# A change to a kernel

A Trainium2 kernel in raw Bass. Each change is traced through the code before it is run; then its result is given, and at the end why.

## The inputs

From the reference program:

~~~python
D_MODEL = 1024
BATCH = 1
SEQ = 512
DEPTH = 4
N_MIXERS = 3
N_A_LAYERS = (DEPTH + 2) // 3
N_B_LAYERS = (DEPTH + 1) // 3
N_C_LAYERS = DEPTH // 3
HEAD_DIM = 64
EPS = 1e-6
A_GROUPS = ((128, 1), (512, 4), (2048, 16))
A_N_GROUPS = len(A_GROUPS)
A_HEADS = 8
A_BLOCK = 128
A_IN = 3 * A_N_GROUPS * A_HEADS * HEAD_DIM
A_OUT = A_HEADS * HEAD_DIM
B_HEADS = 16
B_KV_HEADS = 4
B_IDX_HEADS = 8
B_IDX_DIM = 64
B_TOPK_MAX = 256
B_BLOCK = 128
B_SPLITS = (B_HEADS * HEAD_DIM, B_KV_HEADS * HEAD_DIM, B_KV_HEADS * HEAD_DIM,
            B_IDX_HEADS * B_IDX_DIM, B_IDX_DIM, B_IDX_HEADS)
B_IN = sum(B_SPLITS)
B_OUT = B_HEADS * HEAD_DIM
C_HEADS = 8
C_KDIM = 128
C_VDIM = 128
C_CONV = 4
C_CHUNK = 64
C_CONV_CH = 2 * C_HEADS * C_KDIM + C_HEADS * C_VDIM
C_SPLITS = (C_CONV_CH, C_HEADS * C_VDIM, C_HEADS, C_HEADS)
C_IN = sum(C_SPLITS)
C_OUT = C_HEADS * C_VDIM
D_FF = 4 * D_MODEL
NUM_BUCKETS = 32
MAX_DISTANCE = 2048
A_BIAS_COLS = A_N_GROUPS * A_HEADS
def setup_inputs(seed: int = 0) -> dict:
    key = jax.random.key(seed)
    ks = jax.random.split(key, 21)
    def nrm(k, shape, scale):
        return jax.random.normal(k, shape, jnp.float32) * scale
    def gain(k, shape):
        return 1.0 + 0.05 * jax.random.normal(k, shape, jnp.float32)
    dt = jnp.exp(jax.random.uniform(ks[20], (N_C_LAYERS, C_HEADS), jnp.float32, math.log(1e-3), math.log(1e-1)))
    return {
        'x': nrm(ks[0], (BATCH, SEQ, D_MODEL), 1.0),
        'rel_bias': nrm(ks[1], (NUM_BUCKETS, N_BIAS_COLS), 0.5),
        'norm_mix': gain(ks[2], (DEPTH, D_MODEL)),
        'norm_mlp': gain(ks[3], (DEPTH, D_MODEL)),
        'mlp_w1': nrm(ks[4], (DEPTH, D_MODEL, D_FF), D_MODEL ** -0.5),
        'mlp_w2': nrm(ks[5], (DEPTH, D_FF, D_MODEL), D_FF ** -0.5),
        'a_w_in': nrm(ks[6], (N_A_LAYERS, D_MODEL, A_IN), D_MODEL ** -0.5),
        'a_q_gain': gain(ks[7], (N_A_LAYERS, HEAD_DIM)),
        'a_k_gain': gain(ks[8], (N_A_LAYERS, HEAD_DIM)),
        'a_w_out': nrm(ks[9], (N_A_LAYERS, A_OUT, D_MODEL), A_OUT ** -0.5),
        'b_w_in': nrm(ks[10], (N_B_LAYERS, D_MODEL, B_IN), D_MODEL ** -0.5),
        'b_q_gain': gain(ks[11], (N_B_LAYERS, HEAD_DIM)),
        'b_k_gain': gain(ks[12], (N_B_LAYERS, HEAD_DIM)),
        'b_w_out': nrm(ks[13], (N_B_LAYERS, B_OUT, D_MODEL), B_OUT ** -0.5),
        'c_w_in': nrm(ks[14], (N_C_LAYERS, D_MODEL, C_IN), D_MODEL ** -0.5),
        'c_conv_w': nrm(ks[15], (N_C_LAYERS, C_CONV, C_CONV_CH), C_CONV ** -0.5),
        'c_a_log': jnp.log(jax.random.uniform(ks[16], (N_C_LAYERS, C_HEADS), jnp.float32, 1.0, 16.0)),
        'c_dt_bias': jnp.log(jnp.expm1(dt)),
        'c_o_gain': gain(ks[17], (N_C_LAYERS, C_VDIM)),
        'c_w_out': nrm(ks[18], (N_C_LAYERS, C_OUT, D_MODEL), C_OUT ** -0.5),
    }
def setup_inputs(seed=0):
    import zlib
    import numpy as np
    out = dict(_drawn_inputs(seed))
    spreads = {}
    factors = {'a_q_gain': 4.203, 'a_k_gain': 4.045, 'b_q_gain': 8.0, 'b_k_gain': 8.0, 'c_o_gain': 3.905}
    for name, (base, spread) in spreads.items():
        noise = np.random.default_rng([zlib.crc32(name.encode()), seed]).standard_normal(out[name].shape)
        drawn = base * np.exp(spread * noise) if base else spread * noise
        out[name] = __import__('jax').numpy.asarray(drawn.astype(out[name].dtype))
    for name, factor in factors.items():
        out[name] = (out[name] * factor).astype(out[name].dtype)
    return out
~~~

## The kernel

This version passes the check below. Parts that the changes do not touch are left out, as marked.

~~~python
import math
from contextlib import ExitStack
import concourse.bass as bass
import numpy as np
from concourse import mybir
F32 = mybir.dt.float32
F32R = mybir.dt.float32r
ALU = mybir.AluOpType
ACT = mybir.ActivationFunctionType
AX = mybir.AxisListType
P = 128
TOK = 512
NB = TOK // P
# ... lines 14 to 52 left out
LEVELS = 7
NMASK = M_LEVEL + LEVELS
# ... lines 55 to 76 left out
def trunk(nc, x_in, rel_bias, params, c_gates, masks, bucket_rows, bias_mask, mlp_w1, mlp_w2,
# ... lines 78 to 92 left out
    with ExitStack() as ctx:
# ... lines 94 to 128 left out
        bank = [ctx.enter_context(nc.psum_tensor(f"bank{k}", [P, TOK], F32)) for k in range(8)]
# ... lines 130 to 172 left out
        kk_done, kv_turned, kv_scaled = sem("kk_done"), sem("kv_turned"), sem("kv_scaled")
        level0_done, qkd_done = sem("level0_done"), sem("qkd_done")
        at_raw, at_done, atl_done = sem("at_raw"), sem("at_done"), sem("atl_done")
        u_done, t_turned, t_init, t_done = sem("u_done"), sem("t_turned"), sem("t_init"), sem("t_done")
        w_done, w_copied, tw_done = sem("w_done"), sem("w_copied"), sem("tw_done")
# ... lines 178 to 240 left out
        bw_row = part(TOK)
        brelu = [bpt[k // 2][:, k % 2, :] for k in range(6)]
        fresh()
        gc_row, beta_row = part(TOK), part(TOK)
        head_sel = part(C_HEADS * P).rearrange("p (h n) -> p h n", h=C_HEADS)
        cmask = part((NMASK - M_DECAY) * P).rearrange("p (k n) -> p k n", n=P)
        gate_in = part(2)
        neg_a = part(1)
        def cols():
            return part(NB * C_HEADS).rearrange("p (c h) -> p c h", c=NB)
        gc_col, beta_col, g_last, e_last, k_decay, beta_g = (cols() for _ in range(6))
        cx = [part(TOK) for _ in range(2)]
        cy = [[part(TOK) for _ in range(3)] for _ in range(2)]
        cg = [part(TOK) for _ in range(2)]
        cth = [part(TOK) for _ in range(2)]
        csq, ors, on = sq, em, ss
        crs = [part(TOK) for _ in range(2)]
        def four():
            return part(TOK).rearrange("p (c n) -> p c n", c=NB)
        qn, kn, qe, grow, decay, qkd, at = (four() for _ in range(7))
        atl = [four() for _ in range(3)]
        Tm, Um, Wm = four(), four(), four()
        v_beta, k_beta, k_dec, wt = four(), four(), four(), four()
        vn = [part(P) for _ in range(2)]
        state = part(P)
        m_decay, m_last = cmask[:, 0, :], cmask[:, 1, :]
        m_level = [cmask[:, 2 + k, :] for k in range(LEVELS)]
        gz, ge, gu, gl_, gd, gr = (m.rearrange("p c n -> p (c n)")[0:C_HEADS, :] for m in (*atl, Tm, Um, Wm))
        def by_block(m):
            return m.rearrange("p (b n) -> p b n", b=NB)
        def reversed_blocks(m):
            return by_block(m)[:, :, ::-1]
        INDEX_AT = {(0, z): 2 * z for z in range(4)}
        INDEX_AT.update({(2 + z // 2, 2 * (z % 2)): 8 + 2 * z for z in range(4)})
        INDEX_AT.update({(6 + z // 2, 2 * (z % 2)): 16 + 2 * z for z in range(4)})
        ROUNDS = TOPK // 8
        def on_pe(m):
            return m % 2 == 1 and KINDS[layers[m // 2]] == 0
        def ss_before(m):
            return 7 * sum(not on_pe(k) for k in range(m))
        def summed_before(m):
            return 7 * sum(on_pe(k) for k in range(m))
        def norm_gain(m):
            return (G_MIX if m % 2 == 0 else G_MLP) + CT * layers[m // 2]
        def flat(m):
            return m.rearrange("p c n -> p (c n)")
        def bk4(k):
            return bank[k][:].rearrange("p (c n) -> p c n", c=NB)
# ... lines 289 to 294 stand in the diff
        FILL_W = {k: 38 + 7 * k - 4 for k in range(1, LEVELS)}
        FILL_TW = {k: 38 + 7 * k for k in range(1, LEVELS)}
        mem = {0: dict(sq=[asq], rs=ars), 1: dict(sq=bsq, rs=brs)}
        def b_unit(u):
            f, z = divmod(u, NB)
            return f, z, B_ORDER[z]
        def b_masked(u):
            f, z, _ = b_unit(u)
            return 3 * f + (0, None, 1, 2)[z]
        def b_stat(f, k):
            o = 24 * (f % 2) + 8 * k
            return bstat[:, o:o + 8]
        def b_fill(s):
            first, share = B_EARLY
            return max(0, share * (s - first)), max(0, min(96, share * (s - first + 1)))
        def b_ended(i, s):
            lo, hi = b_fill(s)
            tiles = [(n, t) for n in (chunk_at["bo", i, 0], chunk_at["bo", i, 1]) for t in range(tile0[n], tile0[n + 1])]
            return [x for k, x in enumerate(tiles) if lo < 12 * k + 12 <= hi]
        first_a = {i: A_UNITS * sum(KINDS[j] == 0 for j in layers if j < i) for i in layers}
        first_pair = {i: first_a[i] // A_PAIR_UNITS for i in layers}
        def out_chunk(i):
            return chunk_at[({0: "ao", 1: "bo", 2: "out"}[KINDS[i]], i, {0: 1, 1: 2, 2: 0}[KINDS[i]])]
        def q_base(kind):
            return min(q_first[i] for i in layers if KINDS[i] == kind)
        def a_blocks(u):
            return 1 if u % A_PAIR_UNITS == 0 else 2
        def a_near(u):
            return u % A_PAIR_UNITS < NB
        def a_stat(f, k):
            o = 80 * (f % 2) + 16 * k
            return astat[:, o:o + 16]
        def a_share(G):
            total = 24 * 6 * (A_PAIRS - 1)
            return min(total, total * G // A_FILL), min(total, total * (G + 1) // A_FILL)
        def a_tiles(i):
            return [(k, chunk_at["aqk", i, k], tile0[chunk_at["aqk", i, k]] + j)
                    for k in range(3, 3 * A_PAIRS) for j in range(2)]
        def a_ended(i, G):
            lo, hi = a_share(G)
            return [x for j, x in enumerate(a_tiles(i)) if lo < 24 * j + 24 <= hi] if G >= 0 else []
        def a_q(i, k, n, t):
            return q_first[i] + 2 * k + t - tile0[n]
        def a_qk_tile(k, j):
            return aq[k // 3 % 2][2 * (k % 3) + j]
        def by_class(m):
            return m.rearrange("p (j r) -> p r j", r=NB)
        def tanh_index(h, k):
            if k == 3:
                return 4 * h + 3 + (3 if h + 1 < C_HEADS else 0)
# ... lines 345 to 429 left out
        def _(pool):
            def split(n, value=None):
# ... lines 432 to 434 left out
                for c in range(0, CT, 2):
                    k = slice(c, c + 2)
                    ins = nc.gpsimd.tensor_tensor(w_lo[s][:, k, :], raw[s][:, k, :], w_hi[s][:, k, :].bitcast(F32),
                                                  ALU.subtract)
# ... lines 439 to 464 left out
                        split_ahead(chunk_at["aqk", i, k // 2])
                for v in range(6):
                    if v == 0:
                        qk_scale(0, Q + 5, aq[0][5])
                    split_ahead(chunk_at["av", i, v])
                for s in range(A_UNITS + 4):
                    if 1 <= s <= A_UNITS:
                        weights_scaled(s - 1)
                    part(2 * s)
                    part(2 * s + 1)
            def mixer_b(i):
                n0, Q = first_chunk["bkw", i], q_first[i]
                def masked(u):
                    f, z, b = b_unit(u)
                    t, n = b_masked(u), P * (b + 1)
                    pool.wait_ge(bbias_loaded[f % 2], 32 * (f // 2 + 1))
                    pool.wait_ge(mask_ready, 4 - b)
                    if t >= 2:
                        pool.wait_ge(l_done, 2 * (4 * ((t - 2) // 3) + (0, 2, 3)[(t - 2) % 3] + 1))
                    nc.gpsimd.tensor_tensor(btm[t % 2][:, :, 0:n], bbias[f % 2][:, :, TOK - n:TOK],
                                            score[b].unsqueeze(1).to_broadcast([P, 2, n]), ALU.add).then_inc(tm_done, 1)
                pool.wait_ge(copied, copy_first[i] + 1)
                pool.wait_ge(rs_done, 2 * list(layers).index(i) + 1)
                nc.gpsimd.tensor_tensor(bki, bki, rs, ALU.mult).then_inc(ki_ready, 1)
                for k in range(4):
                    split_ahead(n0 + k)
                dst = bk + bq
                for k in range(10):
                    if k:
                        qk_scale(1, Q + k - 1, dst[k - 1])
                    if k % 2:
                        split_ahead(n0 + 4 + k // 2)
                qk_scale(1, Q + 9, dst[9])
                for u in range(B_UNITS):
                    f, z, b = b_unit(u)
                    if b:
                        masked(u)
                    for n in (chunk_at["bo", i, 0], chunk_at["bo", i, 1]):
                        if u >= 2 and any(t + 1 == tile0[n + 1] for _, t in b_ended(i, u - 2)):
                            split_ahead(n)
                for s in range(B_UNITS - 2, B_UNITS + 4):
                    for n in (chunk_at["bo", i, 0], chunk_at["bo", i, 1]):
                        if any(t + 1 == tile0[n + 1] for _, t in b_ended(i, s)):
                            split_ahead(n)
            def mixer_c(i):
                n0 = first_chunk["cab", i]
                for k in range(3):
                    split_ahead(n0 + k)
                for h in range(C_HEADS):
# ... lines 514 to 520 stand in the diff
                        split_ahead(n0 + 3 + 2 * h)
                        split_ahead(n0 + 4 + 2 * h)
            nc.gpsimd.memset(eps_col[:], EPS).then_inc(scaled, 1)
            nc.gpsimd.memset(eps2_col[:], EPS * EPS).then_inc(scaled, 1)
            for n in range(2):
                split(n)
            for i in layers:
                (mixer_a, mixer_b, mixer_c)[KINDS[i]](i)
                if KINDS[i] == 0:
                    for k in range(2):
                        split_ahead(chunk_at["ao", i, k])
                elif KINDS[i] == 1:
                    for k in (2, 3):
                        split_ahead(chunk_at["bo", i, k])
                else:
                    for k in range(4):
                        split_ahead(first_chunk["out", i] + k)
                n = first_chunk["mlp", i]
                with pool.Fori(0, QUARTERS - 1) as q:
                    for k in range(8):
                        split(n + k, q * 8 + (n + k + 3))
                for k in range(8):
                    split_ahead(n + 8 * (QUARTERS - 1) + k)
        @block.scalar
        def _(act):
            def rounding(n, raw_v=None, lin_v=None):
                s = n % 2
                raw_v = raw_value[n] if raw_v is None else raw_v
                lin_v = tile0[max(n - 1, 0)] if lin_v is None else lin_v
                act.wait_ge(raw_loaded[s], raw_v)
                if not isinstance(lin_v, int) or lin_v > 0:
                    act.wait_ge(lin_done, lin_v)
                nc.scalar.activation(w_hi[s][:], raw[s][:], ACT.Copy).then_inc(w_hi_done, 1)
            def round_ahead(m):
                if m + 2 < N:
                    rounding(m + 2)
            def prepare(m, c, x0):
                act.wait_ge(x_added, x0 + c + 1)
                gain = norm_gain(m) + c
                nc.scalar.activation(h_hi[:, c, :], x[:, c, :], ACT.Copy, scale=par[:, gain:gain + 1]).then_inc(hh_done, 1)
                if c >= 2 and on_pe(m):
                    act.wait_ge(sq_summed, summed_before(m) + c - 1)
                elif c >= 2:
                    act.wait_ge(ss_added, ss_before(m) + max(1, c - 2))
                nc.scalar.activation(sq[c % 2], x[:, c, :], ACT.Square).then_inc(sq_done, 1)
            def norm(m, kind):
                act.wait_ge(norm_sum, m + 1)
                attention = kind in (0, 1)
                if attention:
# ... lines 570 to 590 left out
            def hidden(j, g):
# ... lines 592 to 596 left out
                nc.scalar.activation(g_hi[:, j, :], gsq[j % 2], ACT.Copy).then_inc(gh_done, 1)
# ... lines 598 to 619 left out
            def copy_tile(t, dst, src, **kw):
                act.wait_ge(lin_done, t + 1)
                nc.scalar.activation(dst, src, ACT.Copy, **kw).then_inc(copied, 1)
# ... lines 623 to 626 left out
            def qk_tile(kind, t, Q, dst, gain, query):
# ... lines 628 to 637 left out
                nc.scalar.activation(blocks(dst), src, ACT.Copy, scale=par[:, gain:gain + 1]).then_inc(q_evac, 1)
            def values(t, c, dst, far=False):
                act.wait_ge(lin_done, t + 1)
                for z in range(2):
                    b = 2 * (t % 2) + z
                    r = b + (NB if far else 0)
                    ins = nc.scalar.activation(dst[:, b, c:c + CW], lin_bank[t % 2][:, CW * z:CW * z + CW], ACT.Copy,
# ... lines 645 to 662 left out
            def mixer_a(li, i):
# ... lines 664 to 673 left out
                def group_values(g):
                    n = chunk_at["av", i, 2 * g + 1]
                    for b in range(NB):
                        act.wait_ge(lin_done, tile0[n] + b // 2 + 1)
                        r = b + (NB if g else 0)
                        nc.scalar.activation(av[:, b, TOK * g:TOK * g + TOK], bank[2 + b][:], ACT.Copy,
# ... lines 680 to 707 left out
                for s in range(A_UNITS + 6):
# ... lines 709 to 723 left out
                    if 2 <= s < A_UNITS + 2 and s - 2 >= 3 * A_PAIR_UNITS:
# ... lines 725 to 727 left out
                        nc.scalar.activation(apt[u % 3], bank[4 + u % 2][:], ACT.Copy).then_inc(at_copied, 1)
                    part(2 * s + 1)
                    if z == 4 and f:
                        act.wait_ge(ay_done, F0 + f)
                        nc.scalar.activation(g_hi[:, f - 1, :], o_near[(f - 1) % 2], ACT.Copy).then_inc(yh_done, 1)
                round_ahead(chunk_at["ao", i, 0])
            def mixer_b(li, i):
# ... lines 735 to 758 left out
                def copy_turned(u):
# ... lines 760 to 763 left out
                    nc.scalar.activation(bpt[u % 3][:, 0, 0:n], bank[4][:, 0:n], ACT.Copy).then_inc(pt_copied[0], 1)
# ... lines 765 to 771 left out
                for k in range(4):
# ... lines 773 to 775 left out
                    if k == 0:
                        act.wait_ge(iw_turned, 1)
                        nc.scalar.activation(bw.rearrange("p b n -> p (b n)"), bank[4][:, 0:NB * B_IDX],
                                             ACT.Copy).then_inc(iw_ready, 1)
# ... lines 780 to 795 left out
                for s in range(B_UNITS + 6):
# ... lines 797 to 803 left out
                    if z == 2 and f:
                        act.wait_ge(rinv_spread, f)
                        act.wait_ge(y_done, f - 1) if f > 1 else act.wait_ge(qk_ready, Q + 10)
                        nc.scalar.activation(brs, stat_bank[:], ACT.Copy).then_inc(rinv_copied, 1)
                    if z == 3 and f:
                        act.wait_ge(y_done, f)
                        nc.scalar.activation(g_hi[:, f - 1, :], byf, ACT.Copy).then_inc(yh_done, 1)
# ... lines 811 to 825 left out
            def mixer_c(li, i):
# ... lines 827 to 830 left out
                act.dma_start(gate_in[C8, :], c_gates).then_inc(cmask_loaded, 16)
                round_ahead(n0)
                act.wait_ge(copied, copy_first[i] + 1)
                nc.scalar.activation(beta_row[C8, :], beta_row[C8, :], ACT.Tanh, scale=0.5).then_inc(gate_exp, 1)
                act.wait_ge(cmask_loaded, 32)
                act.wait_ge(gate_z, 1)
                nc.scalar.activation(ge, gz, ACT.Abs).then_inc(gate_exp, 1)
                act.wait_ge(gate_exp, 2)
                nc.scalar.activation(ge, ge, ACT.Exp, scale=-1.0).then_inc(gate_exp, 1)
                nc.scalar.activation(neg_a[C8, :], gate_in[C8, 0:1], ACT.Exp).then_inc(gate_exp, 1)
                act.wait_ge(gate_ln, 1)
                nc.scalar.activation(gl_, gu, ACT.Ln).then_inc(gate_exp, 1)
                round_ahead(n1)
                act.wait_ge(cols_turned, 1)
                nc.scalar.activation(flat(gc_col), bank[2][:, 0:32], ACT.Copy).then_inc(cols_copied, 1)
                nc.scalar.activation(flat(beta_col), bank[3][:, 0:32], ACT.Copy).then_inc(cols_copied, 1)
                act.wait_ge(cols_copied, 2)
                nc.scalar.activation(beta_g, gc_col, ACT.Exp).then_inc(col_exp, 1)
                act.wait_ge(last_spread, 1)
                nc.scalar.activation(flat(e_last), bank[4][:, 0:32], ACT.Exp).then_inc(col_exp, 1)
                c_tanh(i, [(0, 0), (0, 1), (0, 2)])
                act.wait_ge(col_exp, 3)
                nc.scalar.activation(k_decay, k_decay, ACT.Exp).then_inc(col_exp, 1)
                act.preload_act_table_set("natural_log_exp_and_others")
                def squares(h):
                    if h >= 2:
                        act.wait_ge(osum_done, h - 1)
                    for k in range(2):
                        act.wait_ge(silu_done, tanh_index(h, k) + 1)
                        nc.scalar.activation(csq[k], cy[h % 2][k], ACT.Square).then_inc(csq_done, 1)
                def logs(h):
                    for k in range(2):
                        act.wait_ge(csum_done, 2 * h + k + 1)
                        nc.scalar.activation(crs[k], bank[3 + k][:], ACT.Ln, bias=eps_col[:]).then_inc(cln_done, 1)
                def norms(h):
                    for k in range(2):
                        act.wait_ge(cln_done, 2 * h + k + 1)
                        nc.scalar.activation(crs[k], crs[k], ACT.Exp, scale=-0.5).then_inc(crs_done, 1)
                squares(0)
                logs(0)
                norms(0)
                round_ahead(n1 + 1)
                for h in range(C_HEADS):
                    nxt = h + 1 < C_HEADS
                    act.wait_ge(rows_spread, h + 1)
                    nc.scalar.activation(grow, bk4(2), ACT.Exp).then_inc(grow_done, 1)
                    act.wait_ge(age_done, h + 1)
                    nc.scalar.activation(decay, decay, ACT.Exp).then_inc(decay_done, 1)
# ... lines 879 to 886 stand in the diff
                        c_tanh(i, [(h + 1, 0), (h + 1, 1)])
                    act.wait_ge(wt_done, h + 1)
                    nc.scalar.activation(wt, bk4(4), ACT.Copy, scale=-1.0).then_inc(wt_copied, 1)
                    for c in range(NB):
                        act.wait_ge(vn_done, 4 * h + c + 1)
                        nc.scalar.activation(vn[c % 2], bk4(5)[:, c, :], ACT.Copy).then_inc(vn_copied, 1)
                        if c == 0:
                            c_tanh(i, ([(h + 1, 2)] if nxt else []) + [(h, 3)])
                        if c == 1:
                            if nxt:
                                squares(h + 1)
                            act.preload_act_table_set("natural_log_exp_and_others")
                        if c == 2 and nxt:
                            logs(h + 1)
                        if c == 3 and nxt:
                            norms(h + 1)
                    act.wait_ge(o_done, h + 1)
                    nc.scalar.activation(csq[0], bank[2][:], ACT.Square).then_inc(osq_done, 1)
                    act.wait_ge(osum_done, h + 1)
                    nc.scalar.activation(ors, bank[3][:], ACT.Ln, bias=eps_col[:], scale=1.0 / P).then_inc(oln_done, 1)
                    act.wait_ge(oln_done, h + 1)
                    nc.scalar.activation(ors, ors, ACT.Exp, scale=-0.5).then_inc(ors_done, 1)
                    act.wait_ge(y32_done, h + 1)
                    nc.scalar.activation(g_hi[:, h, :], on, ACT.Copy).then_inc(yh_done, 1)
                    if nxt:
                        round_ahead(n1 + 2 * h + 3)
            act.dma_start(par[:], params).then_inc(const_loaded, 16)
            act.dma_start(bucket_sb[0:BUCKETS, :], bucket_rows).then_inc(const_loaded, 16)
            act.dma_start(rb_in[0:BUCKETS, :], rel_bias).then_inc(const_loaded, 16)
            act.dma_start(bmask_sb[0:BIAS_COLS, :], bias_mask).then_inc(const_loaded, 16)
            act.preload_act_table_set("natural_log_exp_and_others")
            act.wait_ge(const_loaded, 80)
            nc.scalar.activation(par[:, G_AQ:G_AQ + 2], par[:, G_AQ:G_AQ + 2], ACT.Copy, scale=-HD ** -0.5).then_inc(scaled, 1)
            nc.scalar.activation(par[:, G_BQ:G_BQ + 1], par[:, G_BQ:G_BQ + 1], ACT.Copy, scale=-HD ** -0.5).then_inc(scaled, 1)
            nc.scalar.activation(par[:, G_CONV:NPARAM], par[:, G_CONV:NPARAM], ACT.Copy, scale=0.5).then_inc(scaled, 1)
            act.wait_ge(scaled, 5)
            act.wait_ge(bias_added, 1)
            nc.scalar.dma_start(bias_dram, bias_rows[0:BIAS_COLS, :]).then_inc(bias_saved, 16)
            for c in range(CT):
                prepare(0, c, 0)
                if c in (3, 7):
                    rounding(c // 4)
            act.wait_ge(bias_saved, 16)
            for li, i in enumerate(layers):
                norm(2 * li, KINDS[i])
                (mixer_a, mixer_b, mixer_c)[KINDS[i]](li, i)
                n0 = out_chunk(i)
                residual(n0, added(li, True) - CT, 2 * li + 1)
# ... lines 935 to 937 left out
        def _(dve):
# ... lines 939 to 945 left out
            def low_x(m, c):
                gain = norm_gain(m) + c
                dve.wait_ge(hh_done, 8 * m + c + 1)
                nc.vector.scalar_tensor_tensor(h_lo[:, c, :], x[:, c, :], par[:, gain:gain + 1],
                                               h_hi[:, c, :].bitcast(F32), ALU.mult, ALU.subtract).then_inc(hl_done, 1)
# ... lines 951 to 961 left out
            def hidden(t, g):
                for j in range(8):
# ... lines 964 to 969 left out
                    nc.vector.tensor_tensor(g_lo[:, j, :], gsq[j % 2], g_hi[:, j, :].bitcast(F32),
                                            ALU.subtract).then_inc(gl_done, 1)
# ... lines 972 to 997 left out
            def mixer_a(li, i):
# ... lines 999 to 1026 left out
                def sums(f):
                    dve.wait_ge(aln_done, F0 + f + 1)
                    nm, ln, lse = a_stat(f, 0), a_stat(f, 3), a_stat(f, 4)
                    nc.vector.tensor_tensor(lse[:, 0:8], ln[:, 0:8], nm[:, 0:8], ALU.subtract)
                    nc.vector.tensor_tensor(lse[:, 8:16], nm[:, 8:16], ln[:, 8:16], ALU.subtract).then_inc(alse_done, 1)
# ... lines 1032 to 1036 left out
                def mixed(f):
                    near, far, M = o_near[f % 2], o_far[f % 2], 2 * (F0 + f)
                    dve.wait_ge(ao_done, U0 + 8 * f + 8)
                    nc.vector.tensor_tensor(near, near, far, ALU.subtract).then_inc(amix_step, 1)
# ... lines 1041 to 1045 left out
                def low(f):
                    dve.wait_ge(yh_done, y_first[i] + f + 1)
                    nc.vector.tensor_tensor(g_lo[:, f, :], o_near[f % 2], g_hi[:, f, :].bitcast(F32),
                                            ALU.subtract).then_inc(yl_done, 1)
# ... lines 1050 to 1086 left out
            def mixer_b(li, i):
# ... lines 1088 to 1150 left out
                def low(f):
                    dve.wait_ge(yh_done, y_first[i] + f + 1)
                    nc.vector.tensor_tensor(g_lo[:, f, :], byf, g_hi[:, f, :].bitcast(F32), ALU.subtract).then_inc(yl_done, 1)
# ... lines 1154 to 1211 left out
            def c_gates_steps(i):
# ... lines 1213 to 1231 left out
                link(nc.vector.tensor_scalar(gd, gu, 1.0, None, ALU.subtract))
# ... lines 1233 to 1246 left out
            def mixer_c(li, i):
# ... lines 1248 to 1254 left out
                conv_steps(i, 0, 2, range(4))
                silu(0, 1)
                c_copy(i, 0, 3)
                silu(0, 2)
                dve.wait_ge(col_exp, 1)
                nc.vector.tensor_tensor(beta_g, beta_g, beta_col, ALU.mult)
                dve.wait_ge(last_spread, 1)
                dve.wait_ge(col_exp, 2)
                nc.vector.tensor_tensor(k_decay, bank[4][:, 0:32].rearrange("p (c h) -> p c h", c=NB), gc_col,
                                        ALU.subtract).then_inc(col_exp, 1)
                def normed(h):
                    dve.wait_ge(crs_done, 2 * h + 2)
                    nc.vector.scalar_tensor_tensor(flat(qn), cy[h % 2][0], float(P) ** -0.5, crs[0], ALU.mult, ALU.mult)
                    nc.vector.tensor_tensor(flat(kn), cy[h % 2][1], crs[1], ALU.mult).then_inc(qkn_done, 1)
                def keys_scaled(h):
                    dve.wait_ge(kv_turned, h + 1)
                    nc.vector.tensor_tensor(v_beta, bk4(5), spread(beta_col, h), ALU.mult)
                    nc.vector.tensor_tensor(k_beta, bk4(4), spread(beta_g, h), ALU.mult)
                    if h == 0:
                        dve.wait_ge(col_exp, 4)
                    nc.vector.tensor_tensor(k_dec, bk4(4), spread(k_decay, h), ALU.mult).then_inc(kv_scaled, 1)
                def spread(col, h):
                    return col[:, :, h:h + 1].to_broadcast([P, NB, P])
                beside = {1: ((0, (0, 1, 2)),), 2: ((1, None), (0, (3,))), 3: ((1, (0, 1)),), 4: ((1, (2, 3)),),
                          5: ((2, None), (2, (0,))), 6: ((2, (1, 2, 3)),)}
                normed(0)
                keys_scaled(0)
                for h in range(C_HEADS):
                    nxt = h + 1 < C_HEADS
                    dve.wait_ge(grow_done, h + 1)
                    for c in range(NB):
                        ins = nc.vector.scalar_tensor_tensor(decay[:, c, :], bk4(2)[:, c, :], gc_col[:, c, h:h + 1],
                                                             m_decay, ALU.subtract, ALU.add)
                    ins.then_inc(age_done, 1)
                    dve.wait_ge(qkn_done, h + 1)
                    nc.vector.tensor_tensor(qe, qn, grow, ALU.mult)
                    dve.wait_ge(kk_done, h + 1)
                    dve.wait_ge(decay_done, h + 1)
                    nc.vector.tensor_tensor(at, bk4(6), decay, ALU.mult).then_inc(at_raw, 1)
                    dve.wait_ge(at_raw, h + 1)
                    nc.vector.tensor_tensor(at, at, bk4(3), ALU.mult).then_inc(at_done, 1)
                    dve.wait_ge(at_done, h + 1)
                    nc.vector.tensor_tensor(Um, at, m_level[0].unsqueeze(1).to_broadcast([P, NB, P]),
                                            ALU.mult).then_inc(level0_done, 1)
                    dve.wait_ge(level0_done, h + 1)
                    nc.vector.tensor_tensor(Um, ident.unsqueeze(1).to_broadcast([P, NB, P]), Um,
                                            ALU.subtract).then_inc(u_done, 1)
                    nc.vector.tensor_tensor(qkd, bk4(7), decay, ALU.mult).then_inc(qkd_done, 1)
# ... lines 1303 to 1314 stand in the diff
                            else:
                                conv_steps(i, h + 1, tile, steps)
                    if nxt:
                        silu(h + 1, 0)
                        silu(h + 1, 1)
                    for c in range(NB - 1):
                        dve.wait_ge(ds_done, 3 * h + c + 1)
                        src = bank[6 + c % 2][:, 0:P]
                        if c == 0:
                            nc.vector.tensor_copy(state, src).then_inc(state_done, 1)
                            if nxt:
                                silu(h + 1, 2)
                            silu(h, 3)
                        else:
                            nc.vector.scalar_tensor_tensor(state, state, e_last[:, c, h:h + 1], src, ALU.mult,
                                                           ALU.add).then_inc(state_done, 1)
                    if nxt:
                        normed(h + 1)
                    dve.wait_ge(ors_done, h + 1)
                    nc.vector.scalar_tensor_tensor(on, bank[2][:], par[:, G_CO:G_CO + 1], ors, ALU.mult,
                                                   ALU.mult).then_inc(on_done, 1)
                    dve.wait_ge(on_done, h + 1)
                    dve.wait_ge(silu_done, tanh_index(h, 3) + 1)
                    nc.vector.tensor_tensor(on, on, cg[h % 2], ALU.mult).then_inc(y32_done, 1)
                    if nxt:
                        keys_scaled(h + 1)
                    dve.wait_ge(yh_done, y_first[i] + h + 1)
                    nc.vector.tensor_tensor(g_lo[:, h, :], on, g_hi[:, h, :].bitcast(F32), ALU.subtract).then_inc(yl_done, 1)
                    if nxt:
                        c_copy(i, h + 1, 3)
            dve.wait_ge(bias_mm, 1)
            for k in range(3):
                a, z = TOK * k, min(RW, TOK * k + TOK)
                ins = nc.vector.tensor_tensor(bias_rows[0:BIAS_COLS, a:z], bank[(2, 3, 6)[k]][0:BIAS_COLS, 0:z - a],
                                              bmask_sb[0:BIAS_COLS, a:z], ALU.add)
            ins.then_inc(bias_added, 1)
            for c in range(CT):
                dve.wait_ge(x_turned, c + 1)
                nc.vector.tensor_copy(x[:, c, :], bank[4 + c % 2][:]).then_inc(x_added, 1)
                if c:
                    dve.wait_ge(x_added, c)
                    low_x(0, c - 1)
                    sum_square(0, c - 1)
            dve.wait_ge(x_added, CT)
            low_x(0, CT - 1)
            sum_square(0, CT - 1)
            for li, i in enumerate(layers):
                (mixer_a, mixer_b, mixer_c)[KINDS[i]](li, i)
# ... lines 1363 to 1371 left out
        def _(pe):
# ... lines 1373 to 1730 left out
            def in_halves(out, lhsT, rhs, start, stop):
                for z in (0, HD):
                    mm = nc.tensor.matmul(out[z:z + HD], lhsT[:, z:z + HD], rhs, start=start, stop=stop)
                return mm
            def mixer_c(li, i):
# ... lines 1736 to 1746 left out
                    else:
                        for k in range(4):
                            a, z = max(lo, 24 * k), min(hi, 24 * k + 24)
                            if a < z:
                                product(n1 + 2 * h + k // 2, tile0[n1] + 4 * h + k, H, CT, a - 24 * k, z - 24 * k, None, 0, None)
                fill(0, 0, 60)
                pe.wait_ge(gates_ready, 1)
                for k, rows in enumerate((gc_row, beta_row)):
                    for c in range(NB):
                        mm = nc.tensor.transpose(bank[2 + k][:, C_HEADS * c:C_HEADS * c + C_HEADS],
                                                 rows[C8, P * c:P * c + P], ident[C8, C8])
                mm.then_inc(cols_turned, 1)
                fill(0, 60, 84)
                pe.wait_ge(cols_copied, 2)
                pe.wait_ge(cmask_loaded, 32)
                in_halves(bank[4][:, 0:32], m_last, gc_col.rearrange("p c h -> p (c h)"), start=True,
                                 stop=True).then_inc(last_spread, 1)
                fill(0, 84, 96)
                def norm_sums(h):
                    for k in range(2):
                        pe.wait_ge(csq_done, 2 * h + k + 1)
                        if k == 1:
                            pe.wait_ge(wt_copied, h) if h else pe.wait_ge(col_exp, 3)
                        in_halves(bank[3 + k][:], ones, csq[k], start=True, stop=True).then_inc(csum_done, 1)
                def key_products(h):
                    pe.wait_ge(qkn_done, h + 1)
                    for c in range(NB):
                        in_halves(bk4(6)[:, c, :], kn[:, c, :], kn[:, c, :], start=True, stop=True)
                    for c in range(NB):
                        mm = in_halves(bk4(7)[:, c, :], kn[:, c, :], qn[:, c, :], start=True, stop=True)
                    mm.then_inc(kk_done, 1)
                def turn_keys(h):
                    for c in range(NB):
                        nc.tensor.transpose(bk4(4)[:, c, :], kn[:, c, :], ident)
                    pe.wait_ge(silu_done, tanh_index(h, 2) + 1)
                    for c in range(NB):
                        mm = nc.tensor.transpose(bk4(5)[:, c, :], cy[h % 2][2][:, P * c:P * c + P], ident)
                    mm.then_inc(kv_turned, 1)
                norm_sums(0)
                key_products(0)
                turn_keys(0)
                for h in range(C_HEADS):
                    filled = [0]
                    def filler(to):
                        fill(h + 1, filled[0], to)
                        filled[0] = to
                    if h:
                        pe.wait_ge(on_done, h)
                    in_halves(bank[2][:], head_sel[C8, h, :], gc_row[C8, :], start=True, stop=True)
# ... lines 1796 to 1830 stand in the diff
                    mm.then_inc(wt_done, 1)
                    filler(FILL["wt"])
                    for c in range(NB):
                        mm = in_halves(bk4(5)[:, c, :], Um[:, c, :], v_beta[:, c, :], start=True, stop=c == 0)
                        if c:
                            if c == 1:
                                pe.wait_ge(wt_copied, h + 1)
                            pe.wait_ge(state_done, 3 * h + c)
                            mm = in_halves(bk4(5)[:, c, :], wt[:, c, :], state, start=False, stop=True)
                        mm.then_inc(vn_done, 1)
                        if c:
                            in_halves(bk4(2)[:, c, :], state, qe[:, c, :], start=True, stop=False)
                        filler(FILL["vn"][c])
                        if c == 2 and h + 1 < C_HEADS:
                            norm_sums(h + 1)
                        pe.wait_ge(vn_copied, 4 * h + c + 1)
                        mm = in_halves(bk4(2)[:, c, :], vn[c % 2], qkd[:, c, :], start=c == 0, stop=True)
                        if c == NB - 1:
                            mm.then_inc(o_done, 1)
                        else:
                            in_halves(bank[6 + c % 2][:, 0:P], k_dec[:, c, :], vn[c % 2], start=True,
                                             stop=True).then_inc(ds_done, 1)
                        filler(FILL["ds"][c])
                    pe.wait_ge(osq_done, h + 1)
                    in_halves(bank[3][:], ones, csq[0], start=True, stop=True).then_inc(osum_done, 1)
                    if h + 1 < C_HEADS:
                        key_products(h + 1)
                    filler(FILL["osum"])
                    if h + 1 < C_HEADS:
                        turn_keys(h + 1)
            pe.wait_ge(const_loaded, 80)
            for k in range(3):
                a, z = TOK * k, min(RW, TOK * k + TOK)
                mm = nc.tensor.matmul(bank[(2, 3, 6)[k]][0:BIAS_COLS, 0:z - a], rb_in[0:BUCKETS, :], bucket_sb[0:BUCKETS, a:z],
                                      start=True, stop=True)
            mm.then_inc(bias_mm, 1)
            pe.wait_ge(x_loaded, 16 * NB)
            for c in range(CT):
                if c >= 2:
                    pe.wait_ge(x_added, c - 1)
                for b in range(NB):
                    mm = nc.tensor.transpose(bank[4 + c % 2][:, P * b:P * b + P], x_tok[:, b, P * c:P * c + P], ident)
                mm.then_inc(x_turned, 1)
            for li, i in enumerate(layers):
                (mixer_a, mixer_b, mixer_c)[KINDS[i]](li, i)
                out_proj(li, i)
                mlp(li, i)
            pe.wait_ge(x_added, added(len(layers), False))
# ... lines 1879 to 1893 left out
def constants():
# ... lines 1895 to 1902 left out
    for k in range(LEVELS):
# ... lines 1904 to 1946 left out
~~~

## The check

Each version is built for the chip and then run in the instruction-level simulator with its race detector on. The run must end, and the outputs must be finite and agree with the reference within bounds. A version can fail by a data race, a semaphore race, a deadlock, NaN or inf, wrong values, a read of memory that it has not written, or a refusal by the build. The simulator fills memory that was never written with NaN and refuses most reads of bytes that still belong to an earlier tile.

## Change 1, to the kernel above

~~~diff
--- before.py
+++ after.py
@@ -289,6 +289,8 @@
         def halves_of(m, k, second):
             v = m.rearrange("p c (b z s) -> p c b z s", z=2, s=1 << k)
             return v[:, :, :, 1 if second else 0, :]
+        def of_pair(m, z):
+            return m[:, 2 * z:2 * z + 2]
         def packed(bank_k, k):
             return bank[bank_k][:, 0:NB * 64].rearrange("p (c b s) -> p c b s", c=NB, s=1 << k)
         FILL = dict(rows=34, t=38, wt=82, vn=(83, 85, 87, 89), ds=(84, 86, 88, 91), osum=96)
@@ -514,7 +516,7 @@
                     pool.wait_ge(at_done, h + 1)
                     for k in range(1, LEVELS):
                         if k > 3:
-                            pool.wait_ge(w_done, 6 * h + k - 3)
+                            pool.wait_ge(w_done, 2 * (6 * h + k - 3))
                         nc.gpsimd.tensor_tensor(atl[k % 3], at, m_level[k].unsqueeze(1).to_broadcast([P, NB, P]),
                                                 ALU.mult).then_inc(atl_done, 1)
                     if h + 1 < C_HEADS:
@@ -879,8 +881,9 @@
                     act.wait_ge(t_turned, h + 1)
                     nc.scalar.activation(Tm, bk4(2), ACT.Copy).then_inc(t_init, 1)
                     for k in range(1, LEVELS):
-                        act.wait_ge(w_done, 6 * h + k)
-                        nc.scalar.activation(Wm, bk4(3), ACT.Copy).then_inc(w_copied, 1)
+                        for z in range(2):
+                            act.wait_ge(w_done, 2 * (6 * h + k - 1) + z + 1)
+                            nc.scalar.activation(of_pair(Wm, z), of_pair(bk4(3), z), ACT.Copy).then_inc(w_copied, 1)
                         if k == 2 and nxt:
                             round_ahead(n1 + 2 * h + 2)
                     if nxt:
@@ -1303,12 +1306,13 @@
                     if nxt:
                         c_copy(i, h + 1, 0)
                     for k in range(1, LEVELS):
-                        dve.wait_ge(tw_done, 6 * h + k)
-                        if k < LEVELS - 1:
-                            a = halves_of(Tm, k, False)
-                            nc.vector.tensor_tensor(a, a, packed(6, k), ALU.subtract).then_inc(t_done, 1)
-                        a = halves_of(Um, k, True)
-                        nc.vector.tensor_tensor(a, a, packed(7, k), ALU.subtract).then_inc(u_done, 1)
+                        for z in range(2):
+                            dve.wait_ge(tw_done, 2 * (6 * h + k - 1) + z + 1)
+                            if k < LEVELS - 1:
+                                a = of_pair(halves_of(Tm, k, False), z)
+                                nc.vector.tensor_tensor(a, a, of_pair(packed(6, k), z), ALU.subtract).then_inc(t_done, 1)
+                            a = of_pair(halves_of(Um, k, True), z)
+                            nc.vector.tensor_tensor(a, a, of_pair(packed(7, k), z), ALU.subtract).then_inc(u_done, 1)
                         for tile, steps in beside[k] if nxt else ():
                             if steps is None:
                                 c_copy(i, h + 1, tile)
@@ -1796,35 +1800,37 @@
                     in_halves(bank[3][:], head_sel[C8, h, :], beta_row[C8, :], start=True,
                                      stop=True).then_inc(rows_spread, 1)
                     filler(FILL["rows"])
-                    pe.wait_ge(u_done, 7 * h + 1)
+                    pe.wait_ge(u_done, 13 * h + 1)
                     for c in range(NB):
                         mm = nc.tensor.transpose(bk4(2)[:, c, :], Um[:, c, :], ident)
                     mm.then_inc(t_turned, 1)
                     filler(FILL["t"])
                     for k in range(1, LEVELS):
-                        if k == 1:
-                            pe.wait_ge(t_init, h + 1)
-                        else:
-                            pe.wait_ge(t_done, 5 * h + k - 1)
                         pe.wait_ge(atl_done, 6 * h + k)
-                        for c in range(NB):
-                            mm = in_halves(bk4(3)[:, c, :], atl[k % 3][:, c, :], Tm[:, c, :], start=True, stop=True)
-                        mm.then_inc(w_done, 1)
+                        for z in range(2):
+                            if k == 1:
+                                pe.wait_ge(t_init, h + 1)
+                            else:
+                                pe.wait_ge(t_done, 10 * h + 2 * (k - 2) + z + 1)
+                            for c in (2 * z, 2 * z + 1):
+                                mm = in_halves(bk4(3)[:, c, :], atl[k % 3][:, c, :], Tm[:, c, :], start=True, stop=True)
+                            mm.then_inc(w_done, 1)
                         filler(FILL_W[k])
-                        pe.wait_ge(w_copied, 6 * h + k)
-                        pe.wait_ge(u_done, 7 * h + k)
                         if k == 1:
                             pe.wait_ge(qkd_done, h + 1)
-                        for c in range(NB):
-                            if k < LEVELS - 1:
-                                in_halves(packed(6, k)[:, c], Um[:, c, :], halves_of(Wm, k, False)[:, c],
-                                                 start=True, stop=True)
-                        for c in range(NB):
-                            mm = in_halves(packed(7, k)[:, c], Wm[:, c, :], halves_of(Um, k, True)[:, c],
-                                                  start=True, stop=True)
-                        mm.then_inc(tw_done, 1)
+                        for z in range(2):
+                            pe.wait_ge(w_copied, 2 * (6 * h + k - 1) + z + 1)
+                            pe.wait_ge(u_done, 13 * h + 1 + (2 * (k - 2) + z + 1 if k > 1 else 0))
+                            for c in (2 * z, 2 * z + 1):
+                                if k < LEVELS - 1:
+                                    in_halves(packed(6, k)[:, c], Um[:, c, :], halves_of(Wm, k, False)[:, c],
+                                              start=True, stop=True)
+                            for c in (2 * z, 2 * z + 1):
+                                mm = in_halves(packed(7, k)[:, c], Wm[:, c, :], halves_of(Um, k, True)[:, c],
+                                               start=True, stop=True)
+                            mm.then_inc(tw_done, 1)
                         filler(FILL_TW[k])
-                    pe.wait_ge(u_done, 7 * h + 7)
+                    pe.wait_ge(u_done, 13 * h + 13)
                     pe.wait_ge(kv_scaled, h + 1)
                     for c in range(NB):
                         mm = in_halves(bk4(4)[:, c, :], k_beta[:, c, :], Um[:, c, :], start=True, stop=True)
~~~

### Trace

1. The hunks, in order.
- `of_pair(m, z)`: a new view `m[:, 2*z:2*z+2]`, two of the four column blocks of one tensor.
- Pool `mixer_c`: the `w_done` threshold before rewriting `atl[k % 3]` is doubled.
- ScalarE `mixer_c`: the copy `bank[3]` to `Wm` becomes two copies, each with its own `w_done` wait and `w_copied` increment.
- VectorE `mixer_c`: the updates of `Tm` from `bank[6]` and `Um` from `bank[7]` are split in two; `tw_done`, `t_done`, `u_done` step per half.
- TensorE `mixer_c`: the matmuls into `bank[3]`, `bank[6]`, `bank[7]` are split in two; the `t_done`, `w_copied`, `u_done` thresholds are rewritten.

2. Counts per head, with `LEVELS = 7`, so k runs 1 to 6.
- `w_done`, `w_copied`, `tw_done`: 6 levels times 2 halves, 12 each.
- `t_done`: k = 1 to 5, times 2, 10.
- `u_done`: 1 from `ident - Um` plus 12, so 13. This agrees with `13 * h`.
- After 8 heads the totals are 96, 80 and 104. Each semaphore is still incremented by one engine only. Other waits on these semaphores, if any exist, would stand in left-out lines; the printed ones are all in the diff.

3. Do the thresholds name the intended increments?
- ScalarE waits `2 * (6h + k - 1) + z + 1`: h=0, k=1 gives 1, 2; h=0, k=4 gives 7, 8; h=7, k=6 gives 95, 96. TensorE's increment number for (h, k, z) is 12h + 2(k-1) + z + 1, the same values. The `tw_done` and `w_copied` waits use the same formula.
- `t_done` wait `10h + 2(k-2) + z + 1`: h=0, k=2 gives 1, 2, the two updates of level 1; k=6 gives 9, 10, those of level 5; h=7, k=6, z=1 gives 80, the total.
- `u_done` wait: k=1 gives 13h + 1; h=0, k=2 gives 2, 3, the halves of level 1; k=6 gives 10, 11, level 5. `13h + 13` is the last half of level 6; h=7 gives 104.
No wait exceeds what its producer supplies, and each is met by the matching half.

4. Can the engines wait in a cycle? Level k: TensorE's W matmuls need `t_done` of level k-1; ScalarE needs `w_done`; TensorE's TW matmuls need `w_copied` of level k and `u_done` of level k-1; VectorE needs `tw_done` of level k. Every wait points to an earlier instruction in this chain, so there is no deadlock.

5. Pool and `atl`. At k=4, h=0 the Pool writes `atl[1]` after `w_done >= 2`, both halves of level 1, the readers of `atl[1]`. At k=6, h=7 the wait is 2 * 45 = 90, the end of level 3 (84 + 6). For k = 1 to 3 of head h the guard is `pool.wait_ge(at_done, h + 1)`. VectorE raises that after it has waited `tw_done` 12h in head h-1, which a matmul issued after all W matmuls raises. The Trainium skill, "TensorE: Matmul & The Clock Gate", states that matmuls start and end in program order, so the slot is free.

6. SBUF halves. `Wm`, `Tm`, `Um` have shape [P, 4, 128]; half z is blocks 2z and 2z+1. In `halves_of` and `packed` the axis c is dimension 1, so `of_pair` slices the right axis, and both operands get shape [P, 2, b, s].
- Is `Wm` half z overwritten while level k-1 still reads it? The copy waits on `w_done` of level k, raised by a matmul issued after every TW matmul of level k-1. Program-order completion closes it.
- Is `Um` half 0 written by VectorE while the z=1 matmuls read `Um`? They read `Um[:, 2]` and `Um[:, 3]` only; the bytes are disjoint.
- `Tm` half z is read at level k+1 after `t_done` of the same half, and is written after `tw_done`, which follows the level's W matmuls.
Each VectorE subtract has one PSUM input, as before. The SBUF side holds.

7. `bank[3]`. It is `[P, TOK]` F32: 512 values, 2048 bytes per partition, one whole bank. Half 0 is bytes 0 to 1023 and half 1 is bytes 1024 to 2047. `in_halves` writes partitions 0 to 63 and 64 to 127, all four quadrants, and the copy reads all 128 partitions. Trip h=0, k=1:
- TensorE waits `atl_done >= 1`, `t_init >= 1`, writes blocks 0 and 1, then `mm.then_inc(w_done, 1)` makes 1.
- TensorE at z=1 waits `t_init >= 1` again, already met, and writes blocks 2 and 3.
- ScalarE passes `act.wait_ge(w_done, 1)` and reads `of_pair(bk4(3), 0)`.
Does anything order that read against the z=1 matmuls? TensorE's first wait on ScalarE's copy is `pe.wait_ge(w_copied, 1)`, which comes after both halves and after `filler(FILL_W[1])`. ScalarE's read waits only for increment 1, not 2. Nothing orders them. The Trainium skill, "PSUM — Partial Sum Buffer", states that a TensorE write and a ScalarE read on one bank and quadrant collide even at disjoint columns, and that the guard must go by bank and quadrant, not by address. This pair is a bank conflict. Before the change the single copy waited for all four blocks.

8. Later levels repeat it. At k=2, z=1 TensorE waits `t_done >= 2`, a VectorE event, which says nothing about ScalarE's copy of half 0 released by `w_done >= 3`. The same holds through h=7, k=6.

9. `bank[6]` and `bank[7]`. `packed` covers columns 0 to 255; half 0 is bytes 0 to 511 and half 1 is bytes 512 to 1023 of the same bank. At h=0, k=1, z=0 the matmuls end with `tw_done` = 1 and VectorE reads half 0 of `bank[6]`, then of `bank[7]`. TensorE at z=1 waits `w_copied >= 2` and `u_done >= 1`; neither follows VectorE's z=0 reads, which raise `t_done` 1 and `u_done` 2. It then writes half 1 of both banks on all quadrants. This is a second unordered write and read on a shared bank.

10. Written-bits. Every split matmul has `start=True, stop=True` and overwrites its own block, so no accumulation group is broken. The `qkd_done` wait still precedes the first write of `bank[7]` at k=1. Reuse across levels by address is guarded: TW of level k half z waits for the `u_done` of the same half of level k-1.

11. Weighing. The counts agree, no cycle exists, shapes and operands are legal, and SBUF accesses are ordered. The fault is in PSUM: halves of one bank are handed over separately. The first met is step 7, at h=0, k=1, ScalarE's read of `bank[3]` half 0 against TensorE's writes of half 1, unordered on every schedule; step 9 follows in the same level. The addresses are disjoint, so only a bank-level check sees it, and the check counts bank conflicts. The forecast is a data race by PSUM bank conflict.

Verdict before the run: it fails with a data race (chance of passing: 6 in 100).

### Result

The version failed with a data race.

~~~text
PsumBankConflict: PSUM bank conflict (core 0): Activation READ(bank3) and the earlier PE WRITE(bank3) both use PSUM bank 3, partitions 0-31, and nothing orders them: the earlier instruction is PE instruction #5908 and engine Activation is only synchronized with PE instructions through #5905.
Prior Instruction I-14123 :  PE Matmult out=[dt.float32@bank3_set+384:[[512, 64], [1, 128]]] in=[dt.float32@arena_set+16067:[[20840, 128], [1, 128]], dt.float32@arena_set+15043:[[20840, 128], [1, 64]]] start_tensor_calc=True stop_tensor_calc=True tile_size=(128, 64) tile_position=(0, 0) 
Current Instruction I-3483 : ACT Activation wait:S[w_done]>=1 out=[dt.float32@arena_set+16707:[[20840, 128], [1, 256]]] in=[dt.float32@bank3_set:[[512, 128], [1, 256]], 0, 1, 0] func=ActivationFunctionType.Copy  update:S[w_copied]++1
~~~

## Trying a fix

Step 7 found it: the `w_done` >= 1 copy of `bank3` covers PE through #5905, while #5908 writes block 3 (offset 384). Step 9's same slip needs mending. Each half needs its own bank; another wait would serialize the halves. Banks 2, 4 and 5 are idle during the levels.

~~~diff
--- before.py
+++ after.py
@@ -884,5 +884,5 @@
                         for z in range(2):
                             act.wait_ge(w_done, 2 * (6 * h + k - 1) + z + 1)
-                            nc.scalar.activation(of_pair(Wm, z), of_pair(bk4(3), z), ACT.Copy).then_inc(w_copied, 1)
+                            nc.scalar.activation(of_pair(Wm, z), of_pair(bk4(3 - z), z), ACT.Copy).then_inc(w_copied, 1)
                         if k == 2 and nxt:
                             round_ahead(n1 + 2 * h + 2)
@@ -1311,7 +1311,7 @@
                             if k < LEVELS - 1:
                                 a = of_pair(halves_of(Tm, k, False), z)
-                                nc.vector.tensor_tensor(a, a, of_pair(packed(6, k), z), ALU.subtract).then_inc(t_done, 1)
+                                nc.vector.tensor_tensor(a, a, of_pair(packed(6 - 2 * z, k), z), ALU.subtract).then_inc(t_done, 1)
                             a = of_pair(halves_of(Um, k, True), z)
-                            nc.vector.tensor_tensor(a, a, of_pair(packed(7, k), z), ALU.subtract).then_inc(u_done, 1)
+                            nc.vector.tensor_tensor(a, a, of_pair(packed(7 - 2 * z, k), z), ALU.subtract).then_inc(u_done, 1)
                         for tile, steps in beside[k] if nxt else ():
                             if steps is None:
@@ -1814,5 +1814,5 @@
                                 pe.wait_ge(t_done, 10 * h + 2 * (k - 2) + z + 1)
                             for c in (2 * z, 2 * z + 1):
-                                mm = in_halves(bk4(3)[:, c, :], atl[k % 3][:, c, :], Tm[:, c, :], start=True, stop=True)
+                                mm = in_halves(bk4(3 - z)[:, c, :], atl[k % 3][:, c, :], Tm[:, c, :], start=True, stop=True)
                             mm.then_inc(w_done, 1)
                         filler(FILL_W[k])
@@ -1824,8 +1824,8 @@
                             for c in (2 * z, 2 * z + 1):
                                 if k < LEVELS - 1:
-                                    in_halves(packed(6, k)[:, c], Um[:, c, :], halves_of(Wm, k, False)[:, c],
+                                    in_halves(packed(6 - 2 * z, k)[:, c], Um[:, c, :], halves_of(Wm, k, False)[:, c],
                                               start=True, stop=True)
                             for c in (2 * z, 2 * z + 1):
-                                mm = in_halves(packed(7, k)[:, c], Wm[:, c, :], halves_of(Um, k, True)[:, c],
+                                mm = in_halves(packed(7 - 2 * z, k)[:, c], Wm[:, c, :], halves_of(Um, k, True)[:, c],
                                                start=True, stop=True)
                             mm.then_inc(tw_done, 1)
~~~

Half 1 moves to banks 2, 4 and 5; no count or space total changes. `t_init` frees bank 2; `keys_scaled` reads banks 4 and 5 before the head's first `u_done`. Between levels, `w_copied` and `u_done` guard each bank, and `u_done` 13h + 13 precedes their later reuse. The remaining risk is a left-out user of these banks, likely none because the fillers likely use banks 0 and 1. A pass is expected. Chance of passing: 90 in 100.

The patched version passed the check.

The run confirms that the two halves pass with banks of their own and unchanged waits; the patched version was not run on a chip. The patch cures the fault and keeps the overlap of the halves, but takes banks 2, 4 and 5 during the levels. That the fillers stay off them was guessed at left-out lines. The hunks for `packed` were not tested alone, so step 9's conflict is not proven by a run.

## Why change 1 failed

The deciding rule is in the Trainium skill, "PSUM — Partial Sum Buffer": two engines on one bank and quadrant must be ordered even at disjoint columns. That page reports wrong read data and status 1004 when they overlap, so a chip would be harmed too where the two overlap in time (not run).

The trace in hindsight. Step 7 decided it: it found ScalarE's read under `w_done >= 1` unordered against the z=1 matmuls into `bank[3]`.

The result agrees with step 11's point that only a bank-level check sees disjoint addresses: the detector reports it. Step 9's conflict on `bank[6]` and `bank[7]` was not reported, since the run stopped earlier; the patched version does not have it. Step 2 left aside any waits in left-out lines; the patched version keeps the same thresholds and passes. Step 5's ordering of the early `atl` writes also leans on VectorE's in-order queue, which it did not state.

To carry over. When a change splits a PSUM handoff into halves with a semaphore step per half, check that each half lies in a bank (or quadrant) of its own, or that a wait orders one engine's access to the first half against the other engine's access to the second. Without either, disjoint columns of one bank and quadrant can still collide. When a half moves to another bank, find that bank's last reader and the wait on it.
